# A change to a kernel

A Trainium2 kernel in Tile. Each change is traced through the code before it is run; then its result is given, and at the end why.

## The inputs

From the reference program:

~~~python
D_MODEL = 1024
BATCH = 1
SEQ = 512
DEPTH = 1
DEC_BATCH = 8
DEC_SEQ = 4
PAST_LEN = 2048
PAGE_SIZE = 128
D_ATT = D_MODEL // 2
D_SSM = D_MODEL - D_ATT
HEAD_DIM = 64
N_HEADS = D_ATT // HEAD_DIM
SSM_GROUP = 16
N_SSM_GROUPS = D_SSM // SSM_GROUP
SSM_STATE = 64
BRANCHES = ((128, 1), (512, 4), (2048, 16))
W_MAX = max(w for w, _ in BRANCHES)
N_BUCKETS = 32
MAX_DISTANCE = W_MAX
D_FF = ((8 * D_MODEL // 3 + 127) // 128) * 128
D_PLE = 256
D_IN = 3 * D_ATT + D_SSM
BLOCK_Q = 128
EPS = 1e-6
NEG = -1e30
kernel_name = 'hybrid_dilated_attn_s5_decoder_step'
_drawn_inputs = setup_inputs
def setup_inputs(seed: int = 0) -> dict:
    key = jax.random.key(seed)
    ks = iter(jax.random.split(key, 40))
    f32 = jnp.float32
    def nrm(shape, scale):
        return scale * jax.random.normal(next(ks), shape, f32)
    def gain(shape):
        return 1.0 + 0.05 * jax.random.normal(next(ks), shape, f32)
    cache_len = min(W_MAX, PAST_LEN)
    G, N, I = N_SSM_GROUPS, SSM_STATE, SSM_GROUP
    return {
        'x_prompt': nrm((BATCH, SEQ, D_MODEL), 1.0),
        'x_sample': nrm((DEC_BATCH, DEC_SEQ, D_MODEL), 1.0),
        'p_prompt': nrm((DEPTH, BATCH, SEQ, D_PLE), 1.0),
        'p_sample': nrm((DEPTH, DEC_BATCH, DEC_SEQ, D_PLE), 1.0),
        'cache_k': nrm((DEPTH, DEC_BATCH, cache_len, N_HEADS, HEAD_DIM), 1.0),
        'cache_v': nrm((DEPTH, DEC_BATCH, cache_len, N_HEADS, HEAD_DIM), 1.0),
        'state_ssm_re': nrm((DEPTH, DEC_BATCH, G, N), 0.1),
        'state_ssm_im': nrm((DEPTH, DEC_BATCH, G, N), 0.1),
        'rel_bias': nrm((N_BUCKETS, N_HEADS), 0.5),
        'w_in': nrm((DEPTH, D_MODEL, D_IN), D_MODEL ** -0.5),
        'w_out': nrm((DEPTH, D_MODEL, D_MODEL), D_MODEL ** -0.5),
        'norm_mix': gain((DEPTH, D_MODEL)),
        'norm_att_out': gain((DEPTH, D_ATT)),
        'norm_ssm_out': gain((DEPTH, D_SSM)),
        'norm_ffn': gain((DEPTH, 2, D_MODEL)),
        'ffn_w_gate': nrm((DEPTH, 2, D_MODEL, D_FF), D_MODEL ** -0.5),
        'ffn_w_up': nrm((DEPTH, 2, D_MODEL, D_FF), D_MODEL ** -0.5),
        'ffn_w_down': nrm((DEPTH, 2, D_FF, D_MODEL), D_FF ** -0.5),
        'ssm_a_re': -0.5 * jnp.exp(nrm((DEPTH, G, N), 0.02)),
        'ssm_a_im': jnp.pi * jnp.arange(N, dtype=f32)[None, None, :] + nrm((DEPTH, G, N), 0.02),
        'ssm_log_dt': jax.random.uniform(next(ks), (DEPTH, G), f32, math.log(1e-3), math.log(1e-1)),
        'ssm_b_re': nrm((DEPTH, G, N, I), (2 * I) ** -0.5),
        'ssm_b_im': nrm((DEPTH, G, N, I), (2 * I) ** -0.5),
        'ssm_c_re': nrm((DEPTH, G, I, N), (2 * N) ** -0.5),
        'ssm_c_im': nrm((DEPTH, G, I, N), (2 * N) ** -0.5),
        'ssm_d': nrm((DEPTH, D_SSM), 1.0),
        'w_glu': nrm((DEPTH, D_SSM, D_SSM), D_SSM ** -0.5),
        'b_glu': nrm((DEPTH, D_SSM), 0.01),
        'norm_ple': gain((DEPTH, D_MODEL)),
        'w_ple_gate': nrm((DEPTH, D_MODEL, D_MODEL), D_MODEL ** -0.5),
        'w_ple_proj': nrm((DEPTH, D_PLE, D_MODEL), D_PLE ** -0.5),
        'norm_final': gain((D_MODEL,)),
    }
def setup_inputs(seed=0):
    import zlib
    import numpy as np
    out = dict(_drawn_inputs(seed))
    spreads = {}
    factors = {'ssm_a_re': 17.137, 'b_glu': 24.797, 'norm_ple': 8.0}
    for name, (base, spread) in spreads.items():
        noise = np.random.default_rng([zlib.crc32(name.encode()), seed]).standard_normal(out[name].shape)
        drawn = base * np.exp(spread * noise) if base else spread * noise
        out[name] = __import__('jax').numpy.asarray(drawn.astype(out[name].dtype))
    for name, factor in factors.items():
        out[name] = (out[name] * factor).astype(out[name].dtype)
    return out
~~~

## The kernel

This version passes the check below. Parts that the changes do not touch are left out, as marked.

~~~python
import math
from contextlib import ExitStack
import numpy as np
import concourse.bass as bass
import concourse.tile as tile
from concourse import mybir
from concourse.masks import make_identity
from concourse._compat import with_exitstack
F32 = mybir.dt.float32
F32R = mybir.dt.float32r
I32 = mybir.dt.int32
AF = mybir.ActivationFunctionType
ALU = mybir.AluOpType
AX = mybir.AxisListType
P = 128
D = 1024
KB = D // P
S = 512
DB, DS = 8, 4
NS = DB * DS
NT = S + NS
HT = NT // 2
FF = 2816
FB = FF // P
DA = 512
HB = DA // P
NH, HD = 8, 64
G, N, I = 32, 64, 16
T = 8
NC = S // T
CC = NC + 2 * DB
CY = NC + DB
PAST = 2048
EPS = 1e-6
NEG = -1e30
BRANCHES = ((128, 1), (512, 4), (2048, 16))
NBUCK = 32
OHF, OHN, OHB, OHW, OHP = 0, 128, 256, 768, 896
OHC = OHP + 640
WB = 4
RB = 3
FG = (((0, 11), (11, 11)),) * 2
WK = 6
KO = [4, 5, 6, 7, 0, 1, 2, 3]
TS = True
ENG = {mybir.EngineType.SP}
MAINS = [(t[0], int(t[1])) for t in ("q0 q1 q2 q3 u0 u1 k0 u2 k1 u3 k2 v0 k3 v1 v2 v3 g0 g1 g2 g3 o0 o1 o2 o3 o4 o5 o6 o7 ").split()]
ORDER = ("SQ B M F B M F E E M E M E QR M SQ E SQ SQ M B B SQ E SQ SA SQ M B SQ SA B SA SQ SA M E SQ M E E SQ "
         "M E B SQ M K K SQ B SA SQ E M E SQ M SA SA E aq SQ M SQ SA SQ M SB E SQ SA SQ E SQ M V SQ K SQ SB SB "
         "SA SA SQ SB SB SB aq aq SB SB SQ SQ E K SB SB SB M E at M ap E M V E SQ M at V aq K SQ SQ K E O0 ap "
         "aq at SQ M O0 at G SQ ap ap G aq V E at aq aq ap O0 O0 at M E M aq ap M at E O0 at SQ aq O0 ap ap O0 "
         "B E aq O0 M E at O0 aq ap SQ O0 M SQ at B O0 ap O0 O1 X O1 O0 O0 at E O0 O1 O1 M aq O1 O1 at O1 X ap "
         "aq M E ap O1 O1 aq at aq O1 aq O1 at at O1 ap at X O1 ap ap O1 ap O1 X X E ")
MIX = {mybir.EngineType.PE, mybir.EngineType.Pool, mybir.EngineType.DVE, mybir.EngineType.Activation}
def _bucket(dist):
    exact = NBUCK // 2
    ratio = np.log(np.maximum(dist, 1) / exact) / np.log(2048 / exact)
    large = np.minimum(exact + (ratio * (NBUCK - exact)).astype(np.int64), NBUCK - 1)
    return np.where(dist < exact, dist, large)
def _shape_constants():
    oh = np.zeros((NBUCK + 1, OHC), np.float32)
    def put(cols, dist, branches):
        dist = np.asarray(dist, np.int64)
        cnt = np.zeros(dist.shape, np.int64)
        for b in branches:
            w, d = BRANCHES[b]
            cnt += (dist >= 0) & (dist <= w) & (dist % d == 0)
        bk = _bucket(np.maximum(dist, 0))
        for c, n, k in zip(cols, cnt, bk):
            if n:
                oh[k, c] = 1.0
                oh[NBUCK, c] = math.log(n)
            else:
                oh[NBUCK, c] = NEG
# ... lines 75 to 90 left out
def decoder_step(ctx: ExitStack, tc: tile.TileContext, a: dict, o: list):
    nc = tc.nc
    V, A, PE, SP, Q = nc.vector, nc.scalar, nc.tensor, nc.sync, nc.gpsimd
    def dram(t, off, dims):
        return bass.AP(tensor=t.tensor, offset=t.offset + off, ap=dims)
    base = ctx.enter_context(tc.tile_pool(name="base", bufs=1))
    wpool = ctx.enter_context(tc.tile_pool(name="wpool", bufs=1))
    small = ctx.enter_context(tc.tile_pool(name="small", bufs=2))
    dpool = ctx.enter_context(tc.tile_pool(name="dpool", bufs=1, space=bass.MemoryType.DRAM))
    def sb(pool, shape, name, dt=F32, **kw):
        return pool.tile(shape, dt, name=name, **kw)
    qD = dpool.tile([NS, DA], F32, name="qD")
    btD = dpool.tile([NH, P, 641], F32, name="btD")
    rvD = dpool.tile([NH, 640], F32, name="rvD")
    pD = dpool.tile([8, P, 512], F32, name="pD")
    coD = dpool.tile([8, P, 576], F32, name="coD")
    mD = dpool.tile([P, G, P], F32, name="mD")
    tabD = dpool.tile([4, P, 512], F32, name="tabD")
    ident = sb(base, [P, P], "ident")
    make_identity(nc, ident)
    ones = sb(base, [P, P], "ones")
    V.memset(ones, 1.0)
    eps = sb(base, [P, 1], "eps")
    V.memset(eps, EPS)
    halfpi = sb(base, [P, 1], "halfpi")
    V.memset(halfpi, math.pi / 2)
    gains = sb(base, [P, 6, KB], "gains")
    x = sb(base, [P, KB, NT], "x")
    xh = [sb(base, [P, HB, NT], f"xh{i}", F32R) for i in range(2)]
    xl = [sb(base, [P, HB, NT], f"xl{i}", F32R) for i in range(2)]
    sel_h = sb(base, [P, NH], "sel_h")
    sel_t = sb(base, [P, 16], "sel_t")
    sel_i = sb(base, [P, I], "sel_i")
    bglu = sb(base, [P, HB], "bglu")
    dsk = sb(base, [P, HB], "dsk")
    bfar = sb(base, [P, NH], "bfar")
    bnear = sb(base, [P, NH], "bnear")
    bb1 = sb(base, [P, DS, NH], "bb1")
    bnew = sb(base, [NS, DB, DS, NH], "bnew")
    h0 = sb(base, [P, 2, DB, 16], "h0")
    hA = sb(base, [P, 2, DB, 16], "hA")
    r8 = sb(base, [P, 16], "r8")
    hfin = sb(base, [P, 2, 16], "hfin")
    hs = sb(base, [P, 2, DB, 16], "hs")
    wlist, wready, wpos = [], [], [0]
    def wplan(src, ks, rot=False):
        wlist.append((src, list(ks), rot))
    def wemit():
        src, ks, rot = wlist[wpos[0]]
        wpos[0] += 1
        nk = len(ks)
        raw = wpool.tile([P, 8, P], F32, name="raw", bufs=RB)
        SP.dma_start(raw[:, :nk, :], src)
        n1 = nk if nk <= 4 else (nk + 1) // 2
        parts = [ks[:n1], ks[n1:]] if n1 < nk else [ks]
        if rot:
            parts.reverse()
        for p in parts:
            hi = wpool.tile([P, 4, P], F32R, name="whi", bufs=WB)
            lo = wpool.tile([P, 4, P], F32R, name="wlo", bufs=WB)
            r = raw[:, ks.index(p[0]):ks.index(p[0]) + len(p), :]
            A.copy(hi[:, :len(p), :], r)
            V.tensor_tensor(lo[:, :len(p), :], r, hi[:, :len(p), :].bitcast(F32), ALU.subtract)
            wready.append((hi, lo, p))
    def wnext():
        while wpos[0] < len(wlist) and len(wready) <= 2:
            wemit()
        return wready.pop(0)
    def mm_tile(ps, operand, ks):
        ks = list(ks)
        done = 0
        while done < len(ks):
            hi, lo, part = wnext()
            for j, k in enumerate(part):
                assert k == ks[done], (part, ks, done)
                zh, zl = operand(k)
                for n, (wt, z) in enumerate(((hi, zh), (hi, zl), (lo, zh))):
                    for h in range(2):
                        PE.matmul(ps[:, h, :HT], wt[:, j, :], z[:, h * HT:(h + 1) * HT],
                                  start=done == 0 and n == 0, stop=done == len(ks) - 1 and n == 2)
                done += 1
    def mm_pair(p0, p1, operand):
        hs_ = [wready.pop(0) for _ in range(4)]
        for hf in range(2):
            for ps, (hi, lo, part) in ((p0, hs_[hf]), (p1, hs_[2 + hf])):
                for j, k in enumerate(part):
                    zh, zl = operand(k)
                    for n, (wt, z) in enumerate(((hi, zh), (hi, zl), (lo, zh))):
                        for h in range(2):
                            PE.matmul(ps[:, h, :HT], wt[:, j, :], z[:, h * HT:(h + 1) * HT],
                                      start=hf == 0 and j == 0 and n == 0, stop=hf == 1 and j == 3 and n == 2)
    def wsrc(w, ncol, k0, nk, c0):
        return dram(w, k0 * P * ncol + c0, [[ncol, P], [P * ncol, nk], [1, P]])
    def xk(k):
        return xh[k // HB][:, k % HB, :], xl[k // HB][:, k % HB, :]
    def v2(ap):
        return ap.rearrange("p (h n) -> p h n", h=2)
    copies = []
    def cache_copies():
        n = 2044 * DA
        q = n // 4
        for b in range(DB):
            for src, dst in ((a["cache_k"], o[6]), (a["cache_v"], o[7])):
                for j in range(4):
                    e = q // 16
                    copies.append((dram(dst, b * PAST * DA + j * q, [[e, 16], [1, e]]),
                                   dram(src, (b * PAST + DS) * DA + j * q, [[e, 16], [1, e]])))
    cache_copies()
    def some_copy():
        if copies:
            d, s_ = copies.pop(0)
            SP.dma_start(d, s_)
    class Stat:
        def __init__(self, n, adders=(V,)):
            self.n = n
            self.adders = adders
            self.v = None
            self.accs = []
            self.k = 0
        def add(self, src):
            i = self.k % len(self.adders)
            self.k += 1
            if i == len(self.accs):
                self.accs.append(sb(small, [P, NT], "sacc", bufs=2))
                A.activation(self.accs[i], src, AF.Square)
            else:
                sq = tmp()
                A.activation(sq, src, AF.Square)
                self.adders[i].tensor_tensor(self.accs[i], self.accs[i], sq, ALU.add)
        def steps(self):
            pt = psm()
            last = len(self.accs) - 1
            for i in range(5):
                w = P if i < 4 else NS
# ... lines 225 to 238 left out
            PE.matmul(pb[1][:, :NS], ones[:NS, :], dg[:NS, S:], start=True, stop=True)
            self.v = sb(small, [P, NT], "rstd", bufs=2)
            A.copy(self.v[:, :S], pb[0])
            A.copy(self.v[:, S:], pb[1][:, :NS])
            yield
        def __call__(self):
            if self.v is None:
                for _ in self.steps():
                    pass
            return self.v
    def rsqrt_small(m, t, y):
        V.tensor_scalar(y.bitcast(I32), m.bitcast(I32), -0.5, 1597463007.0, ALU.mult, ALU.add)
        for _ in range(3):
            V.scalar_tensor_tensor(t, y, -0.5, y, ALU.mult, ALU.mult)
            V.tensor_tensor(t, t, m, ALU.mult)
            V.scalar_tensor_tensor(y, t, 1.5, y, ALU.add, ALU.mult)
    def flat(t):
        return t.rearrange("p a b -> p (a b)")
    def split_gain(src, g, hi, lo):
        A.activation(hi, src, AF.Copy, scale=g)
        V.scalar_tensor_tensor(lo, src, g, hi.bitcast(F32), ALU.mult, ALU.subtract)
    def split(src, hi, lo):
        A.copy(hi, src)
        V.tensor_tensor(lo, src, hi.bitcast(F32), ALU.subtract)
    cur = {}
    def tmp():
        return cur["s2"].tile([P, NT], F32, name="s2", tag="s2")
    def s2(shape, name, dt=F32):
        return cur["s2"].tile(shape, dt, name=name, tag="s2")
    def psm(shape=None, name="sm"):
        return cur["sm"].tile(shape or [P, 512], F32, name=name, tag="sm")
    def psm2():
        return cur["acc"].tile([P, 2, 512], F32, name="acc", tag="acc")
    acc = psm2
    def phase(st, n_acc, n_sm, n_s2):
        cur["acc"] = st.enter_context(tc.tile_pool(name="psA", bufs=n_acc, space=bass.MemoryType.PSUM))
        cur["sm"] = st.enter_context(tc.tile_pool(name="psS", bufs=n_sm, space=bass.MemoryType.PSUM))
        cur["s2"] = st.enter_context(tc.tile_pool(name="tmps", bufs=n_s2))
    def ffn_plan(idx):
        wg, wu, wd = (a[n][0, idx] for n in ("ffn_w_gate", "ffn_w_up", "ffn_w_down"))
        for f0, nf in FG[idx]:
            for f in range(nf):
                for w in (wg, wu):
                    wplan(wsrc(w, FF, 0, KB, (f0 + f) * P), range(KB), True)
            for m in KO:
                for k0, nk in dparts(nf):
                    wplan(wsrc(wd, D, f0 + k0, nk, m * P), range(k0, k0 + nk))
    def dparts(nf):
        return [(k, min(8, nf - k)) for k in range(0, nf, 8)]
# ... lines 288 to 320 left out
    def next_norm(gidx, st):
        def f(m):
            st.add(x[:, m, :])
            zh, zl = xk(m)
            split_gain(x[:, m, :], gains[:, gidx, m:m + 1], zh, zl)
        return f
# ... lines 327 to 337 left out
    PLE = [("p", 0), ("p", 1)] + [z for m in range(KB) for z in (("w", m), ("p", m + 2))][:-4] + [("w", KB - 2), ("w", KB - 1)]
# ... lines 339 to 343 left out
    def setup(pool, s4):
# ... lines 345 to 389 left out
        def col(n=1):
            i = n_[0]
            n_[0] += n
            assert n_[0] <= 28
            return q[:, i, :] if n == 1 else q[:, i:i + n, :]
# ... lines 395 to 399 left out
        MAG = 12582912.0
# ... lines 401 to 447 left out
        def cmul(xr, xi, ar, ai, br, bi, t1, t2, neg_im=False):
            V.tensor_tensor(t1, ar, br, ALU.mult)
            V.tensor_tensor(t2, ai, bi, ALU.mult)
            V.tensor_tensor(xr, t1, t2, ALU.subtract)
            V.tensor_tensor(t1, ar, bi, ALU.mult)
            V.tensor_tensor(t2, ai, br, ALU.mult)
            if neg_im:
                V.scalar_tensor_tensor(xi, t1, -1.0, t2, ALU.mult, ALU.subtract)
            else:
                V.tensor_tensor(xi, t1, t2, ALU.add)
# ... lines 458 to 552 left out
        for _ in range(3):
# ... lines 554 to 563 left out
        for hf in range(2):
# ... lines 565 to 591 left out
    def p_rows():
        SP.dma_start(gfin, dram(a["norm_final"], 0, [[0, P], [1, D]]))
        for i in range(5):
            w = P if i < 4 else NS
            pt = s2([P, 256], "pt")
            src = a["p_prompt"] if i < 4 else a["p_sample"]
            SP.dma_start(pt[:w, :], dram(src, i * P * 256 if i < 4 else 0, [[256, w], [1, 256]]))
            yield
            ps = psm([P, 2, P])
# ... lines 601 to 606 left out
    with ExitStack() as st:
        phase(st, 3, 2, 10)
        hpool = st.enter_context(tc.tile_pool(name="hpool", bufs=1))
        spool = st.enter_context(tc.tile_pool(name="spool", bufs=1))
# ... lines 611 to 614 left out
        for _ in range(24):
            PE.matmul(wm[:, :P], ones, ones, start=True, stop=True)
        xts = {}
        for hf in (1, 0):
            for i in range(5):
                w = P if i < 4 else NS
                xts[hf, i] = s2([P, 512], "xt")
                src = a["x_prompt"] if i < 4 else a["x_sample"]
                SP.dma_start(xts[hf, i][:w, :], dram(src, (i * P * D if i < 4 else 0) + hf * 512, [[D, w], [1, 512]]))
            if hf:
                wemit()
                wemit()
        r0 = 0
        for ap, n in ((a["norm_mix"], 8), (a["norm_ple"], 8), (a["norm_att_out"], 4), (a["norm_ssm_out"], 4),
                      (a["b_glu"], 4), (a["ssm_d"], 4)):
            SP.dma_start(gu[r0:r0 + n, :], dram(ap, 0, [[P, n], [1, P]]))
            r0 += n
        ps = psm()
# ... lines 633 to 635 left out
        for hf in (1, 0):
# ... lines 637 to 656 left out
        def work():
            next(gen, None)
# ... lines 659 to 661 left out
        for _ in gen:
            pass
    st2 = Stat(D, (Q, V))
    with ExitStack() as st:
        st.enter_context(tc.manual_schedule(engines=MIX))
        phase(st, 2, 4, 5)
        big = st.enter_context(tc.tile_pool(name="big", bufs=1))
        wkp = st.enter_context(tc.tile_pool(name="wkp", bufs=WK))
        kkp = st.enter_context(tc.tile_pool(name="kkp", bufs=4))
        qbp = st.enter_context(tc.tile_pool(name="qbp", bufs=2))
        sp5 = st.enter_context(tc.tile_pool(name="sp5", bufs=8))
        wk = lambda shape, name: wkp.tile(shape, F32, name=name, tag="wk")
        s5 = lambda shape, name: sp5.tile(shape, F32, name=name, tag="s5")
        kk2 = lambda name: kkp.tile([P, 2, DA], F32, name=name, tag="kk")
        qT = sb(big, [P, HB, NT], "qT")
        kT = sb(big, [P, HB, NT], "kT")
        vt = sb(big, [P, 4, DA], "vt")
        vs = sb(big, [NS, DA], "vs")
        qbd = sb(big, [P, HB, DB, 8], "qbd")
        scs = [sb(big, [P, 4, 4, 32], f"sc{i}") for i in range(2)]
        V.memset(qbd, 0.0)
        f2 = lambda t: t.rearrange("p a b -> p (a b)")
        def proj():
            ps = acc()
            mm_tile(ps, xk, KO)
            return ps
        rstd = st1
        def q_tile(m):
            ps = proj()
            def evac():
                V.scalar_tensor_tensor(v2(qT[:, m, :]), ps[:, :, :HT], 0.125, v2(rstd.v), ALU.mult, ALU.mult)
            return evac
        def q_rows():
            pq = psm([NS, 512])
            for m in range(4):
                PE.transpose(pq[:, m * P:(m + 1) * P], qT[:, m, S:], ident)
            qs = s2([NS, 512], "qs")
            A.copy(qs, pq)
            Q.dma_start(qD, qs)
            for e in range(2):
                pr = slice(64 * e, 64 * e + 64)
                A.copy(qbd[pr, :, :, 4 * e:4 * e + 4], qT[pr, :, S:].rearrange("p m (b t) -> p m b t", b=DB))
            yield
        us = {}
        def u_tile(m):
            hf, bl = divmod(m, 2)
            if bl == 0:
                us[hf] = wk([P, 2, T, CC], "u")
                V.memset(us[hf][:, :, 4:8, NC:CY], 0.0)
                V.memset(us[hf][:, :, 0:4, CY:], 0.0)
            ub = us[hf][:, bl]
            ps = proj()
            def evac():
                for h in range(2):
                    n0, n1 = h * HT, min((h + 1) * HT, S)
                    V.tensor_tensor(ub[:, :, n0 // T:n1 // T].rearrange("p s c -> p c s"),
                                    ps[:, h, :n1 - n0].rearrange("p (c s) -> p c s", s=T),
                                    rstd.v[:, n0:n1].rearrange("p (c s) -> p c s", s=T), ALU.mult)
                for s0, c0 in ((0, NC), (4, CY)):
                    V.tensor_tensor(ub[:, s0:s0 + 4, c0:c0 + DB].rearrange("p s c -> p c s"),
                                    ps[:, 1, S - HT:HT].rearrange("p (c s) -> p c s", s=DS),
                                    rstd.v[:, S:].rearrange("p (c s) -> p c s", s=DS), ALU.mult)
            return evac
        def s5_half(hf):
            pcs = {}
            def load_pc(qd):
                pcs[qd] = wk([P, 2, 4, 2, N], "pc")
                SP.dma_start(pcs[qd].rearrange("p i a b c -> p i (a b c)"),
                             dram(pD, 2 * (2 * hf + qd) * P * 512, [[512, P], [P * 512, 2], [1, 512]]))
            Us = {}
            def chunks_first(bl):
                U = Us[bl] = wk([CC, 8, T, I], "U")
                for sh in range(2):
                    ps = psm([CC, 4, P])
                    for kk in range(4):
                        PE.transpose(ps[:, kk, :], us[hf][:, bl, 7 - (4 * sh + kk), :], ident)
                    A.copy(U[:, :, 4 * sh:4 * sh + 4, :], ps.rearrange("c k (g i) -> c g k i", i=I))
            def rows_first(bl):
                for gh in range(2):
                    ps = psm([P, 4, CC])
                    for g in range(4):
                        PE.transpose(ps[:, g, :], Us[bl][:, 4 * gh + g].rearrange("c k i -> c (k i)"), ident[:CC, :CC])
                    A.copy(UC[:, 8 * bl + 4 * gh:8 * bl + 4 * gh + 4, :], ps)
            tab = wk([P, 2, 8, NC], "tab")
            SP.dma_start(tab.rearrange("p i a b -> p i (a b)"), dram(tabD, 2 * hf * P * 512, [[512, P], [P * 512, 2], [1, 512]]))
            chunks_first(0)
            yield
            UC = wk([P, 16, CC], "UC")
            rows_first(0)
            load_pc(0)
            chunks_first(1)
            yield
            rows_first(1)
            yield
            H = wk([P, 2, 8, CY + 2], "H")
            gs = [H[:, i, :, 1:NC + 1] for i in range(2)]
            for qd in range(2):
                c4 = 2 * hf + qd
                pss = []
                for i in range(2):
                    ps = psm([P, 4, CC])
                    pss.append(ps)
                    for r in range(4):
                        for gp in range(2):
                            PE.matmul(ps[64 * gp:64 * gp + 64, r, :], pcs[qd][:, i, r, gp, :],
                                      UC[:, 8 * qd + 2 * r + gp, :], start=True, stop=True)
                if qd == 0:
                    load_pc(1)
                r_ = slice(4 * qd, 4 * qd + 4)
                t1, t2 = s2([P, 4, NC], "rt"), s2([P, 4, NC], "rt")
                cr, ci = tab[:, 0, r_, :], tab[:, 1, r_, :]
                V.tensor_tensor(t1, pss[0][:, :, :NC], cr, ALU.mult)
                V.tensor_tensor(t2, pss[1][:, :, :NC], ci, ALU.mult)
                V.tensor_tensor(gs[0][:, r_, :], t1, t2, ALU.add)
                V.tensor_tensor(t1, pss[1][:, :, :NC], cr, ALU.mult)
                V.tensor_tensor(t2, pss[0][:, :, :NC], ci, ALU.mult)
                V.tensor_tensor(gs[1][:, r_, :], t1, t2, ALU.subtract)
                for i in range(2):
# ... lines 780 to 782 left out
            R_ = slice(8 * hf, 8 * hf + 8)
            for r in range(8):
                for i in range(2):
                    V.tensor_tensor_scan(gs[i][:, r, :], r8[:, 8 * hf + r:8 * hf + r + 1].to_broadcast([P, NC]),
                                         gs[i][:, r, :], 0.0, ALU.mult, ALU.add)
            yield
            t1, t2, t3 = (s2([P, 8, NC], "rt") for _ in range(3))
            V.tensor_tensor(t1, gs[0], tab[:, 0], ALU.mult)
            V.tensor_tensor(t2, gs[1], tab[:, 1], ALU.mult)
            V.tensor_tensor(t3, gs[0], tab[:, 1], ALU.mult)
            V.tensor_tensor(gs[0], t1, t2, ALU.subtract)
            V.tensor_tensor(t1, gs[1], tab[:, 0], ALU.mult)
            V.tensor_tensor(gs[1], t1, t3, ALU.add)
            V.tensor_copy(hfin[:, :, R_], H[:, :, :, NC])
            V.memset(H[:, :, :, 0], 0.0)
            for i in range(2):
                V.tensor_copy(H[:, i, :, NC:CY], h0[:, i, :, R_].rearrange("p b r -> p r b"))
            oms = {}
            def load_om(bl):
                prb = 2 * hf + bl
                om = wk([P, 2, 4, T * I], "om")
                for i in range(2):
                    SP.dma_start(om[:, i], coD[2 * prb + i].rearrange("p (r l) -> p r l", r=4)[:, :, I:])
                mm = wk([P, 8, P], "mm")
                SP.dma_start(f2(mm), dram(mD, prb * 8 * P, [[G * P, P], [1, 8 * P]]))
                oms[bl] = om, mm
            load_om(0)
            yield
            yss = []
            for bl in range(2):
                om, mm = oms[bl]
                ys = wk([CY, T, 8, I], "ys")
                yss.append(ys)
                pss = [psm([CY, 4, P]) for _ in range(2)]
# ... lines 817 to 831 left out
            for bl in range(2):
                zh, zl = xh[0][:, 2 * hf + bl], xl[0][:, 2 * hf + bl]
                for th in range(2):
                    ps = psm([P, 4, CY])
                    for t in range(4):
                        PE.transpose(ps[:, t, :], yss[bl][:, 4 * th + t].rearrange("c g o -> c (g o)"), ident[:CY, :CY])
                    for c0, c1, n_, sl in ((0, S, T, slice(4 * th, 4 * th + 4)), (S, NT, DS, slice(0, 4)))[:2 - th]:
                        ch = lambda z: z[:, c0:c1].rearrange("p (c t) -> p t c", t=n_)[:, sl, :]
                        split(ps[:, :, (0 if c0 == 0 else NC):(NC if c0 == 0 else CY)], ch(zh), ch(zl))
                yield
        def k_tile(m):
            ps = proj()
            def evac():
                V.tensor_tensor(v2(kT[:, m, :]), ps[:, :, :HT], v2(rstd.v), ALU.mult)
            return evac
        def rows(src, dst):
            ps = psm([P, 4, P])
            for i in range(4):
                PE.transpose(ps[:, i, :], src[:, i * P:(i + 1) * P], ident)
            A.copy(dst, ps)
        def k_rows():
            for m in range(4):
                t_ = s2([P, 4, P], "ko")
                rows(kT[:, m, :], t_)
                SP.dma_start(dram(o[2], m * P, [[DA, P], [P * DA, 4], [1, P]]), t_)
                yield
            ps = psm([NS, 512])
# ... lines 859 to 861 left out
            A.copy(t_, ps)
            SP.dma_start(dram(o[6], 2044 * DA, [[PAST * DA, DB], [DA, DS], [1, DA]]), t_)
            yield
            for gr in range(2):
                pw = [psm([NS, 4, 16], "pw") for _ in range(2)]
                for h in range(NH):
                    pr = slice(64 * (h % 2), 64 * (h % 2) + 64)
                    PE.matmul(pw[h % 2][:, h // 2, :], kT[pr, h // 2, S:], qT[pr, h // 2, S + 16 * gr:S + 16 * gr + 16],
                              start=True, stop=True)
                for e in range(2):
                    V.tensor_tensor(scs[gr][:NS, 3].rearrange("p b (t h) -> p (b t) h", h=NH)[:, :, e::2],
                                    pw[e].rearrange("p h t -> p t h"),
                                    bnew[:, 4 * gr:4 * gr + 4].rearrange("p b t h -> p (b t) h")[:, :, e::2], ALU.add)
            yield
        vT = {}
        def v_tile(m):
            ps = proj()
            def evac():
                vT[m] = tmp()
                V.tensor_tensor(v2(vT[m]), ps[:, :, :HT], v2(rstd.v), ALU.mult)
            return evac
        def v_rows():
            for m in range(4):
                t_ = vT.pop(m)
                rows(t_, vt[:, :, m * P:(m + 1) * P])
                ps = psm([NS, P])
                PE.transpose(ps, t_[:, S:], ident)
                A.copy(vs[:, m * P:(m + 1) * P], ps)
                if m == 3:
                    SP.dma_start(dram(o[3], 0, [[DA, P], [P * DA, 4], [1, DA]]), vt)
                    SP.dma_start(dram(o[7], 2044 * DA, [[PAST * DA, DB], [DA, DS], [1, DA]]), vs)
                yield
        att = qT
        units = [(hp, i) for hp in range(4) for i in range(4)]
        bts, Ls, pts = {}, {}, {}
        def load_bt(hp):
            for e in range(2):
                bts[hp, e] = s5([P, 512], "bt")
                Q.dma_start(bts[hp, e], dram(btD, (2 * hp + e) * P * 641 + 127, [[640, P], [1, 512]]))
        def att_q():
            load_bt(0)
            yield
            for u, (hp, i) in enumerate(units):
# ... lines 905 to 911 left out
                for e in range(2):
                    Ls[u, e] = L = s5([P, 512], "L")
                    mn = sb(small, [P, 4], "mn", bufs=4)
                    mns.append(mn)
                    V.tensor_tensor_reduce(L[:, :w], pss[e][:, :w], bts[hp, e][:, 512 - w:], -1.0, 3e38, ALU.add,
                                           ALU.min, mn[:, 0:1])
                    A.activation(L[:, :w], L[:, :w], AF.Exp, scale=-1.0, bias=mn[:, 0:1], accum_out=mn[:, 1:2])
                for e in range(2):
                    V.reciprocal(mns[e][:, 2:3], mns[e][:, 1:2])
                    A.activation(Ls[u, e][:, :w], Ls[u, e][:, :w], AF.Copy, scale=mns[e][:, 2:3])
                if i == 3 and hp < 3:
                    load_bt(hp + 1)
                yield
        def att_t():
            for u, (hp, i) in enumerate(units):
                w = (i + 1) * P
                if i < 2:
                    ps = psm([P, 2, 256])
                    for e in range(2):
                        L = Ls.pop((u, e))
# ... lines 932 to 936 left out
                else:
                    pts[u] = []
                    for e in range(2):
                        L = Ls.pop((u, e))
# ... lines 941 to 947 left out
        def att_p():
            for u, (hp, i) in enumerate(units):
                pt = pts.pop(u)
                po = psm([P, P], "po")
                for j in range(i + 1):
                    for e in range(2):
                        h = 2 * hp + e
                        PE.matmul(po[64 * e:64 * e + 64, :], vt[:, j, h * HD:(h + 1) * HD],
                                  pt[e][:, j * P:(j + 1) * P], start=j == 0, stop=j == i)
                A.copy(att[:, hp, i * P:(i + 1) * P], po)
                yield
        ck, cv = a["cache_k"], a["cache_v"]
        KD = 3
        def k_load(b, jp, f):
            t_ = kk2("kk")
            r0, step = ((2 * jp, 16), (1536 + 2 * jp, 4))[f]
            Q.dma_start(f2(t_), dram(ck, (b * PAST + r0) * DA, [[step * DA, P], [1, 2 * DA]]))
            return t_
        def sample_scores():
            todo = [(b, jp, f) for b in range(DB) for jp in range(2) for f in range(2)]
            ld, qbs = {}, {}
            def load(n):
                if n < len(todo):
                    ld[n] = k_load(*todo[n])
            def load_q(n):
                if 2 * n < len(todo):
                    b, jp, _ = todo[2 * n]
                    qbs[n] = qbp.tile([P, 2, DA], F32, name="qb", tag="qb")
                    Q.dma_start(f2(qbs[n]), dram(qD, (b * DS + 2 * jp) * DA, [[0, P], [1, 2 * DA]]))
            for n in range(KD):
                load(n)
# ... lines 979 to 990 left out
        def sample_b1():
            kb = {}
            def load(b):
                if b < DB:
                    kb[b] = s5([P, 512], "kb1")
                    Q.dma_start(kb[b], dram(ck, (b * PAST + 1920) * DA, [[DA, P], [1, DA]]))
            load(0)
            yield
# ... lines 999 to 1017 left out
        def sample_out(gr):
            sc = scs[gr]
            s3 = lambda i, n=P: sc[:n, i].rearrange("p b (t h) -> p (b t) h", h=NH)
            bq = lambda t: t[:, None, :].to_broadcast([P, 16, NH])
# ... lines 1022 to 1030 left out
            PE.transpose(ps[:, :P], mx, ident)
            m1 = sb(small, [P, 4], "m1", bufs=2)
            V.tensor_reduce(m1[:, 0:1], ps[:, :P], AX.X, ALU.max)
            dg = sb(small, [P, P], "diag", bufs=2)
            V.tensor_scalar(dg, ident, m1[:, 0:1], None, ALU.mult)
            yield
            pm = psm()
            PE.matmul(pm[:, :P], ones, dg, start=True, stop=True)
            for i, n_ in ((0, P), (1, P), (2, P), (3, NS)):
                V.tensor_tensor(fs(i, n_), fs(i, n_), pm[:n_, :P], ALU.subtract)
            pz = wk([P, 2, 4, 160], "pz")
            pz = [pz[:, i] for i in range(2)]
            dv = lambda t: t.rearrange("p b (t x) -> p b t x", x=40)[:, :, :, 0:8]
            s4v = lambda i, n=P: sc[:n, i].rearrange("p b (t h) -> p b t h", h=NH)
            for i in range(2):
                V.memset(pz[i], 0.0)
                A.activation(dv(pz[i]), s4v(i), AF.Exp)
            A.activation(fs(2), fs(2), AF.Exp)
            A.activation(fs(3, NS), fs(3, NS), AF.Exp)
            yield
            su = s2([P, 4, 4, 8], "su")
            V.tensor_tensor(su, s4v(2), dv(pz[1]), ALU.add)
            V.tensor_tensor(su, su, dv(pz[0]), ALU.add)
            V.tensor_tensor(su[:NS], su[:NS], s4v(3, NS), ALU.add)
            order = [None] + [(j, f) for j in range(DS) for f in range(2)]
            vld = {}
            def load(n):
                if n < len(order):
                    r0, step = (1920, 1) if n == 0 else ((order[n][0], 16), (1536 + order[n][0], 4))[order[n][1]]
                    vld[n] = [wk([P, 2, DA], "vv") for _ in range(2)]
                    for e in range(2):
                        Q.dma_start(vld[n][e], dram(cv, ((4 * gr + 2 * e) * PAST + r0) * DA,
                                                    [[step * DA, P], [PAST * DA, 2], [1, DA]]))
            load(0)
            yield
            ps = psm()
            PE.matmul(ps[:, 0:1], su.rearrange("p b t h -> p (b t h)"), ones[:, 0:1], start=True, stop=True)
            V.reciprocal(m1[:, 1:2], ps[:, 0:1])
            po = psm([P, 512], "po")
            for n, jf in enumerate(order):
                load(n + 1)
                v_ = vld.pop(n)
                for b in range(4):
                    lt = sc[:, 2, b] if n == 0 else pz[jf[1]][:, b, 32 * jf[0]:32 * jf[0] + 32]
                    PE.matmul(po[32 * b:32 * b + 32, :], lt, v_[b // 2][:, b % 2, :], start=n == 0, stop=n == len(order) - 1)
                if n == 0:
                    for b in range(4):
                        PE.matmul(po[32 * b:32 * b + 32, :], sc[:NS, 3, b], vs, start=False, stop=False)
                yield
            rv = s2([P, NH, HD], "rvv")
            V.scalar_tensor_tensor(rv, po.rearrange("p (h d) -> p h d", d=HD), m1[:, 1:2],
                                   sel_h[:, :, None].to_broadcast([P, NH, HD]), ALU.mult, ALU.mult)
            yield
            pf = psm([P, 4, 16], "pf")
            for m in range(4):
                PE.matmul(pf[:, m, :], rv[:, 2 * m:2 * m + 2, :].rearrange("p h d -> p (h d)"), sel_t, start=True, stop=True)
            V.tensor_copy(att[:, :, S + 16 * gr:S + 16 * gr + 16], pf)
            yield
        ssm_st, att_st = Stat(DA, (Q,)), Stat(DA)
        att_st.accs.append(sb(small, [P, NT], "sacc", bufs=2))
        att_sq = att_st.accs[0][:, :S]
        rs = {1: ssm_st, 0: att_st}
        def glu(m):
            ps = acc()
            mm_tile(ps, lambda k: (xh[0][:, k, :], xl[0][:, k, :]), range(4))
            def evac():
                sg = tmp()
                A.activation(v2(sg), ps[:, :, :HT], AF.Sigmoid, bias=bglu[:, m:m + 1])
                z = tmp()
                V.tensor_tensor(z, xh[0][:, m, :].bitcast(F32), xl[0][:, m, :].bitcast(F32), ALU.add)
                V.tensor_tensor(sg, sg, z, ALU.mult)
                ssm_st.add(sg)
                split_gain(sg, gains[:, 4, 4 + m:5 + m], xh[1][:, m, :], xl[1][:, m, :])
            return evac
        def out_tile(half, m, oh, ol):
            ps = acc()
            mm_tile(ps, lambda k: (oh[:, k, :], ol[:, k, :]), range(4))
            def evac():
                t_ = tmp()
                V.tensor_tensor(v2(t_), ps[:, :, :HT], v2(rs[half].v), ALU.mult)
                V.tensor_tensor(x[:, m, :], x[:, m, :], t_, ALU.add)
            return evac
        def att_split():
            for m in range(4):
                sq = att_sq if m == 0 else tmp()[:, :S]
                A.activation(sq, att[:, m, :S], AF.Square)
                if m:
                    V.tensor_tensor(att_sq, att_sq, sq, ALU.add)
                split_gain(att[:, m, :S], gains[:, 4, m:m + 1], xh[0][:, m, :S], xl[0][:, m, :S])
                yield
            sq = s2([P, 4, NS], "sqs")
# ... lines 1122 to 1124 left out
            V.tensor_tensor(t_, att[:, :, S:], gains[:, 4, 0:4][:, :, None].to_broadcast([P, 4, NS]), ALU.mult)
            split(t_, xh[0][:, :, S:], xl[0][:, :, S:])
            yield
        evs = []
        make = {"q": q_tile, "u": u_tile, "k": k_tile, "v": v_tile, "g": glu,
                "o": lambda m: out_tile(1, m, xh[1], xl[1])}
        def mains():
            for c, m in MAINS:
                evs.append(make[c](m))
                yield
        def evacs():
            n = 0
            while True:
                evs[n]()
                n += 1
                yield
        gens = {"M": mains(), "E": evacs(), "F": rstd.steps(), "G": rs[1].steps(), "QR": q_rows(), "SQ": sample_scores(),
                "B": sample_b1(), "SA": s5_half(0), "SB": s5_half(1), "K": k_rows(), "V": v_rows(),
                "aq": att_q(), "at": att_t(), "ap": att_p(), "O0": sample_out(0), "O1": sample_out(1), "X": att_split()}
        total = {"M": len(MAINS), "E": len(MAINS), "F": 2, "G": 2, "QR": 1, "SQ": 34, "B": DB + 2, "SA": 11, "SB": 11,
                 "K": 6, "V": 4, "aq": 17, "at": 16, "ap": 16, "O0": 15, "O1": 15, "X": 5}
        count = dict.fromkeys(gens, 0)
        pos = {c: max(i for i, z in enumerate(MAINS) if z[0] == c) + 1 for c in "qukvgo"}
        at_ = {z: i + 1 for i, z in enumerate(MAINS)}
        n_in = max(pos[c] for c in "qukv")
        def need(t, n):
            if t == "M":
                r = [("E", n - 1)]
                if MAINS[n][0] == "g":
                    r += [("SA", 11), ("SB", 11)]
                if MAINS[n][0] == "o":
                    r += [("E", pos["g"])]
                return r
            if t == "E":
                return [("M", n + 1), ("G" if MAINS[n][0] == "o" else "F", 2)]
            if t == "F":
                return [("M", 1)]
            if t == "G":
                return [("E", pos["g"])]
            if t == "QR":
                return [("E", pos["q"])]
            if t == "SQ":
                return [("QR", 1)] if n else []
            if t == "B":
                return [("QR", 1)] if n > 1 else []
            if t in ("SA", "SB"):
                hf = t == "SB"
                return [("E", at_["u", 2 * hf + 1])] + ([("SA", 9)] if hf and n == 1 else []) + ([("M", n_in)] if n > 8 else [])
            if t == "K":
                return [("E", at_["k", n])] if n < 4 else [("E", max(pos["k"], pos["q"]))]
            if t == "V":
                return [("E", at_["v", n])]
            if t == "aq":
                hp = (n - 1) // 4
                return [("E", max(at_["q", hp], at_["k", hp]))] if n else []
            if t == "at":
                return [("aq", n + 2)]
            if t == "ap":
                return [("at", n + 1), ("V", n // 4 + 1)]
            if t == "O0":
                return [("SQ", 18), ("B", 6), ("K", 6)] + ([("V", 4)] if n > 3 else [])
            if t == "O1":
                return [("SQ", 34), ("B", 10), ("K", 6)] + ([("O0", 15), ("V", 4)] if n > 1 else [])
            if t == "X":
                return [("E", pos["g"])] + ([("ap", 4 * n + 4)] if n < 4 else [("O0", 15), ("O1", 15)])
        def do(t):
            if count[t] >= total[t]:
                return
            for z, c in need(t, count[t]):
                while count[z] < c:
                    do(z)
            count[t] += 1
            next(gens[t])
        for t in ORDER.split():
            do(t)
        for t in total:
            while count[t] < total[t]:
                do(t)
        ps = psm()
        PE.transpose(ps[:32, :P], hfin.rearrange("p i r -> p (i r)"), ident)
        for i in range(2):
            PE.transpose(ps[:, P * (i + 1):P * (i + 2)], hs[:, i].rearrange("p b r -> p (b r)"), ident)
        so = s2([P, 3 * P], "so")
        A.copy(so[:32, :P], ps[:32, :P])
        A.copy(so[:, P:], ps[:, P:3 * P])
        for i in range(2):
            SP.dma_start(dram(o[4 + i], 0, [[P, 16], [1, P]]), so[16 * i:16 * i + 16, :P])
            SP.dma_start(dram(o[8 + i], 0, [[P, P], [1, P]]), so[:, P * (i + 1):P * (i + 2)])
    with ExitStack() as st:
        phase(st, 3, 2, 8)
        st3 = Stat(D)
        alt = st.enter_context(tc.tile_pool(name="alt", bufs=1))
        gfin = sb(alt, [P, D], "gfin")
        pT = [sb(alt, [P, 2, NT], f"pT{i}", F32R) for i in range(2)]
        ah, al = xh[0], xl[0]
        xh[0] = sb(alt, [P, HB, NT], "xh2", F32R)
        xl[0] = sb(alt, [P, HB, NT], "xl2", F32R)
        with ExitStack() as st_h:
            hpool = st_h.enter_context(tc.tile_pool(name="hpool2", bufs=1))
# ... lines 1224 to 1236 left out
        for _ in prep:
            pass
        fin = st.enter_context(tc.tile_pool(name="fin", bufs=1))
# ... lines 1240 to 1243 left out
        def ple_proj(m):
            pp = acc()
            mm_tile(pp, lambda k: (pT[0][:, k, :], pT[1][:, k, :]), range(2))
            ppt[m] = s2([P, NT], "pp")
            A.copy(v2(ppt[m]), pp[:, :, :HT])
        def ple_out(m, ps, c0, n):
            c = slice(c0, c0 + n)
            g1 = s2([P, n], "g1")
            V.tensor_tensor(g1, ps, st3()[:, c], ALU.mult)
            A.activation(g1, g1, AF.Sigmoid)
            V.tensor_tensor(g1, ppt[m][:, c], g1, ALU.mult)
            V.tensor_tensor(x[:, m, c], x[:, m, c], g1, ALU.add)
# ... lines 1256 to 1270 left out
        def finish(i0, i1):
# ... lines 1272 to 1276 left out
            for i in range(i0, i1):
# ... lines 1278 to 1281 left out
                dst = o[0] if i < 4 else o[1]
                SP.dma_start(dram(dst, i * P * D if i < 4 else 0, [[D, w], [1, D]]), xo[:w, i, :])
        ple_proj(0)
        ple_proj(1)
# ... lines 1286 to 1294 left out
        for h, (c0, n, i0, i1) in enumerate(((0, 256, 0, 2), (256, 288, 2, 5))):
            for m in (KB - 2, KB - 1):
                ps = pgs[m - KB + 2][:, h, :n]
                for q, (hi, lo, part) in enumerate(hs_[2 * (m - KB + 2):2 * (m - KB + 2) + 2]):
                    for j, k in enumerate(part):
                        zh, zl = xk(k)
                        for e, (wt, z) in enumerate(((hi, zh), (hi, zl), (lo, zh))):
                            PE.matmul(ps, wt[:, j, :], z[:, c0:c0 + n], start=q == 0 and j == 0 and e == 0,
                                      stop=q == 1 and j == len(part) - 1 and e == 2)
                ple_out(m, ps, c0, n)
                rows_out(m, i0, i1)
            finish(i0, i1)
_INS = ['x_prompt', 'x_sample', 'p_prompt', 'p_sample', 'cache_k', 'cache_v', 'state_ssm_re', 'state_ssm_im',
# ... lines 1308 to 1310 left out
_OUTS = [(1, 512, 1024), (8, 4, 1024), (1, 1, 512, 8, 64), (1, 1, 512, 8, 64), (1, 1, 32, 64), (1, 1, 32, 64),
         (1, 8, 2048, 8, 64), (1, 8, 2048, 8, 64), (1, 8, 32, 64), (1, 8, 32, 64)]
def run_tile(nc, args, outs):
    with tile.TileContext(nc, schedule_with_timeline_sim=TS) as tc:
        with tc.manual_schedule(engines=ENG):
            decoder_step(tc, args, outs)
def kernel(**inputs):
# ... lines 1318 to 1323 left out
    for name, v in given.items():
        arrays[f"in_{name}_dram"] = v
        args[name] = nc.dram_tensor(f"in_{name}_dram", v.shape, mybir.dt.from_np(v.dtype), kind="ExternalInput").ap()
    outs = [nc.dram_tensor(f"out_{i}_dram", s, F32, kind="ExternalOutput").ap() for i, s in enumerate(_OUTS)]
    run_tile(nc, args, outs)
    r = _run(nc, [arrays], core_ids=[0])
    return tuple(r.results[0][f"out_{i}_dram"] for i in range(len(_OUTS)))
~~~

## The check

Each version is built for the chip and then run in the instruction-level simulator with its race detector on. The run must end, and the outputs must be finite and agree with the reference within bounds. A version can fail by a data race, a semaphore race, a deadlock, NaN or inf, wrong values, a read of memory that it has not written, or a refusal by the build. The simulator fills memory that was never written with NaN and refuses most reads of bytes that still belong to an earlier tile. Tile gives a tile its slot at its first write; tiles of one tag take their slots in the order in which the code first writes them, while other ready work may be reordered; a deadlock over slots is found when the kernel is built.

## Change 1, to the kernel above

~~~diff
--- before.py
+++ after.py
@@ -742,16 +742,16 @@
                     for g in range(4):
                         PE.transpose(ps[:, g, :], Us[bl][:, 4 * gh + g].rearrange("c k i -> c (k i)"), ident[:CC, :CC])
                     A.copy(UC[:, 8 * bl + 4 * gh:8 * bl + 4 * gh + 4, :], ps)
+            chunks_first(0)
+            yield
+            UC = wk([P, 16, CC], "UC")
+            rows_first(0)
+            chunks_first(1)
+            yield
+            rows_first(1)
             tab = wk([P, 2, 8, NC], "tab")
             SP.dma_start(tab.rearrange("p i a b -> p i (a b)"), dram(tabD, 2 * hf * P * 512, [[512, P], [P * 512, 2], [1, 512]]))
-            chunks_first(0)
-            yield
-            UC = wk([P, 16, CC], "UC")
-            rows_first(0)
             load_pc(0)
-            chunks_first(1)
-            yield
-            rows_first(1)
             yield
             H = wk([P, 2, 8, CY + 2], "H")
             gs = [H[:, i, :, 1:NC + 1] for i in range(2)]
@@ -1169,7 +1169,7 @@
                 return [("QR", 1)] if n > 1 else []
             if t in ("SA", "SB"):
                 hf = t == "SB"
-                return [("E", at_["u", 2 * hf + 1])] + ([("SA", 9)] if hf and n == 1 else []) + ([("M", n_in)] if n > 8 else [])
+                return [("E", at_["u", 2 * hf + 1])] + ([("SA", 9)] if hf and n <= 1 else []) + ([("M", n_in)] if n > 8 else [])
             if t == "K":
                 return [("E", at_["k", n])] if n < 4 else [("E", max(pos["k"], pos["q"]))]
             if t == "V":
~~~

### Trace

1. Hunk 1, in `s5_half`: the `tab` allocation and its DMA, and `load_pc(0)`, move below `rows_first(1)`. All are tag `wk` (`WK = 6` slots). The first writes go from tab, U0, UC, pc0, U1 to U0, UC, U1, tab, pc0. Hunk 2, in `need`: `hf and n == 1` becomes `hf and n <= 1`, so step 0 of SB also asks for `("SA", 9)`. It touches the emission order and, through it, every rotating tag.

2. Does the moved `tab` or `pc0` get read before its write? The first reader of `pcs[qd]` is the matmul after `H = wk(...)`, and the first of `tab` is `cr, ci = tab[:, 0, r_, :]`. Both lie after the new place. The three yields before `H` remain three, so `"SA": 11` still matches.

3. Is `wk` too small in SA? us[0], U0, UC, U1, tab and pc0 make six. H is the seventh, and U0's last reads are in `rows_first(0)`, emitted earlier, so its slot can come free. us[0] is also finished after `chunks_first(1)`. If us[1] takes a slot meanwhile, U0, U1 and us[0] have already been read. No fault here.

4. Does hunk 2 make the recursion endless? SB 0 calls SA up to count 9. SA with n = 0..8 asks only for E 6, since `[("M", n_in)] if n > 8` starts at n = 9. It terminates.

5. Counts along `ORDER`. Line one ends with M 9, E 9, SA 4. Line two: M10 E10, M11, K K, SA5, E11 M12 E12, M13, SA6 SA7, E13, aq, M14, SA8, M15, then the first `SB`. In the old code SB 0 ran with SA at 8. Now SA 9 is pulled in before it.

6. Following tokens are `E SQ SA SQ E SQ M V`. E goes to 14. The `SA` token is now SA's tenth step, n = 9 > 8, and requires M 16 (`n_in` = position of v3 = 16). M16 is emitted there; its requirement E 14 holds. Then SA10. Then E goes to 15.

7. The next token `M` was v3 in the old code; M is already 16, so it is now n = 16, which is g0. `if MAINS[n][0] == "g": r += [("SA", 11), ("SB", 11)]` applies. SA11 and then SB steps 2 to 11 are all emitted at this point, before the `V` token.

8. Which `s2` tiles are live there? `phase(st, 2, 4, 5)` gives tag `s2` five slots. The v evacuations are positions 12, 14, 15, 16 of MAINS. With E = 15, `vT[m] = tmp()` has been written for v0, v1 and v2. Their only readers are in `v_rows` (`t_ = vT.pop(m)`), and V's count is 0. Nothing in `need` for SB asks for V. Three slots are held.

9. SB steps 2 and 3 take no `s2` tile. The `qd` steps use `t1, t2 = s2(...)`, two tiles: 3 + 2 = 5, which fits. Lines 780 to 782 are left out; the total of 11 fits one yield per `qd`. Next come the scans, then `t1, t2, t3 = (s2([P, 8, NC], "rt") for _ in range(3))`. t1 and t2 are written and take the last two slots. t3's write, `V.tensor_tensor(t3, gs[0], tab[:, 1], ALU.mult)`, precedes `V.tensor_tensor(gs[0], t1, t2, ALU.subtract)`, which still reads both. A sixth slot is needed.

10. Could the reader of vT[0] run earlier? Its transposes on PE and the copy on A are emitted after SB's remaining work, and `MIX` puts PE, Pool, DVE and Activation under the manual schedule, hence written order. SB's later transposes of `yss` on PE precede them and depend on DVE work behind t3. t3 waits for a vT release, and that release waits behind work that needs t3. The cycle closes.

11. Cross-check with the passing order: M16, V, SQ, K, SQ, SB SB (3), SA SA, SQ, SB SB SB (6). At the three-tile step V is 1, so vT[1] and vT[2] plus three `rt` make exactly five; E16 comes later. The count agrees with the constant, and the changed order exceeds it by one.

12. Other places: `wk` in SB. After SA11, both SA `ys` tiles are fully read, so us[1], U0, UC, U1, tab and pc0 fit six. PSUM tags release within their steps. No wrong data arises before the slot cycle.

13. Forecast: the scheduler cannot give t3 of SB a slot while v0 to v2 are held, and the build should report a deadlock. Only different behaviour of hidden lines in `v_rows`' neighbours could change that, and `v_rows` itself is printed.

Verdict before the run: it deadlocks (chance of passing: 4 in 100).

### Result

The version deadlocked.

~~~text
DeadlockException: Deadlock detected!
Tile qb_6922 (needed by I-6923, InstDMACopy from kernel.py::976) is waiting for a slot of tag 'qb' (without tag= or offset=, a tile's tag is its name) of pool 'qbp' (bufs=2); all of that tag's slots are held by qb_6529, qb_6618.
Tile rt_6759 (needed by I-6762, InstTensorTensor from kernel.py::792) is waiting for a slot of tag 's2' of pool 'tmps' (bufs=5); all of that tag's slots are held by rt_6757, rt_6758, s2_6213, s2_6527, s2_6616.
If the tiles on a line above must be live at the same time, raise bufs= for their tag or give some of them another tag.
  line 1328, in kernel: run_tile(nc, args, outs)
  line 1314, in run_tile: with tile.TileContext(nc, schedule_with_timeline_sim=TS) as tc:
~~~

## Trying a fix

Steps 6 to 10 found it: `rt_6759` (line 792) is t3, held off by `rt_6757`, `rt_6758` and three `s2` tiles, vT[0] to vT[2]; the `qb` line is likely collateral. The old `SA` token now pulls M16, so `M` becomes g0. That token must move before `SB`.

~~~diff
--- before.py
+++ after.py
@@ -47,5 +47,5 @@
 MAINS = [(t[0], int(t[1])) for t in ("q0 q1 q2 q3 u0 u1 k0 u2 k1 u3 k2 v0 k3 v1 v2 v3 g0 g1 g2 g3 o0 o1 o2 o3 o4 o5 o6 o7 ").split()]
 ORDER = ("SQ B M F B M F E E M E M E QR M SQ E SQ SQ M B B SQ E SQ SA SQ M B SQ SA B SA SQ SA M E SQ M E E SQ "
-         "M E B SQ M K K SQ B SA SQ E M E SQ M SA SA E aq SQ M SQ SA SQ M SB E SQ SA SQ E SQ M V SQ K SQ SB SB "
+         "M E B SQ M K K SQ B SA SQ E M E SQ M SA SA E aq SQ M SQ SA SQ M SA SB E SQ SQ E SQ M V SQ K SQ SB SB "
          "SA SA SQ SB SB SB aq aq SB SB SQ SQ E K SB SB SB M E at M ap E M V E SQ M at V aq K SQ SQ K E O0 ap "
          "aq at SQ M O0 at G SQ ap ap G aq V E at aq aq ap O0 O0 at M E M aq ap M at E O0 at SQ aq O0 ap ap O0 "
~~~

SA 9 now comes from its own token, `M` emits v3 again, and V 1 precedes SB's scans, so two vT plus three `rt` fill five slots. SB 2 holds us[1], both SA `ys`, U0, UC and U1: exactly six `wk` slots; tab and pc0 then reuse U0 and us[1], already read. The remaining risk is a hidden `wk` user in `sample_scores` or `sample_b1`. Chance of passing: 88 in 100.

The patched version passed the check.

The run confirms that with SA 9 from its own token and `M` again v3 the build ends and the check passes; it was not run on a chip. It cures the fault and keeps both hunks; that SB step 0 no longer comes ahead of SA 9 is what hunk 2 itself asks. "That token must move" is too strong: dropping it gives the same order. The six-slot `wk` count rests on left-out lines 817 to 831. `need` still asks no V of SB.

## Why change 1 failed

The rule comes from the code and the message: a tile's slot frees only after its readers, so when no other slot of the tag can come free, a write that waits for this one deadlocks if those readers in turn wait for that write, through data or through the written order of their engines. In the kernel before the change, the `SA` token after the first `SB` was only n = 8 and asked for no M 16. The `M` token emitted v3, and `V` followed it. `ORDER` alone gave that protection.

On a chip. The build stops while the instructions are being ordered, so no program exists and nothing reaches a chip.

The trace in hindsight. The forecast was right, for the right cause. Steps 5 to 7 found how M 16 moved forward, and steps 8 to 10 decided it; the message confirms their holder list.

The passing patched version bears this out: it changes only the place of one `SA` token. Step 9 rested on left-out lines for one yield per `qd`; the reported line is consistent with it. Step 12 is false where it says that PSUM tags release within their steps: an `acc` tile written in an M step is read in a later E step, and `po` in `sample_out` is held over several yields. Its `wk` count is for SB steps after SA 11; the patched order runs SB 2 and 3 before SA 10, so the passing build does not test that count. The `qb` wait was not foreseen.

To carry over. When a prerequisite in a `need` table changes, replay the order string with counts until a token changes meaning, here from v3 to g0. Then add up the tiles of the rotating tag still waiting for readers that this token's prerequisites do not request.
